# A change to a kernel

A Trainium2 kernel in raw Bass. Each change is traced through the code before it is run; then its result is given, and at the end why.

## The inputs

From the reference program:

~~~python
D_MODEL = 2048
BATCH = 1
SEQ = 256
DEPTH = 1
CHUNK = 64
EPS = 1e-6
RW_HEADS = 16
RW_HEAD_DIM = 64
RW_WIDTH = RW_HEADS * RW_HEAD_DIM
RW_DECAY_RANK = 64
RW_ICL_RANK = 64
RW_GATE_RANK = 160
RW_GN_EPS = 64e-5
RW_SPLITS = (RW_WIDTH, RW_WIDTH, RW_WIDTH, RW_DECAY_RANK, RW_ICL_RANK, RW_GATE_RANK)
RW_IN = 3 * RW_WIDTH + RW_DECAY_RANK + RW_ICL_RANK + RW_GATE_RANK
SA_HEADS = 16
SA_HEAD_DIM = 64
SA_WIDTH = SA_HEADS * SA_HEAD_DIM
SA_SCALE = SA_HEAD_DIM ** -0.5
KV_RANK = 256
IDX_HEADS = 8
IDX_DIM = 64
IDX_SCALE = (IDX_HEADS * IDX_DIM) ** -0.5
TOPK_MAX = 256
Q_BLOCK = 128
REL_BUCKETS = 32
REL_MAX_DIST = 1024
N_BRANCHES = 2
IN_SPLITS = (RW_IN, SA_WIDTH, KV_RANK, IDX_HEADS * IDX_DIM, IDX_DIM, IDX_HEADS, N_BRANCHES * D_MODEL)
IN_TOTAL = RW_IN + SA_WIDTH + KV_RANK + IDX_HEADS * IDX_DIM + IDX_DIM + IDX_HEADS + N_BRANCHES * D_MODEL
PEER_HEADS = 8
PEER_KEYS = 128
PEER_EXPERTS = PEER_KEYS * PEER_KEYS
PEER_QDIM = 256
PEER_HALF = PEER_QDIM // 2
def setup_inputs(seed=0):
    out = dict(first_inputs(seed))
    for name, value in second_inputs(seed + 1).items():
        if name != "x":
            out[name + "_2"] = value
    return out
def setup_inputs(seed=0):
    import zlib
    import numpy as np
    out = dict(_drawn_inputs(seed))
    spreads = {}
    factors = {'ln_x_w': 2.918,
     'kv_norm_g': 3.665,
     'a_out_norm_w_2': 4.53,
     'kv_norm_w_2': 4.888,
     'kv_f_bias_2': 2.699,
     'k_norm_w_2': 8.0,
     'b_norm_w_2': 4.749,
     'b_q_norm_w_2': 8.0,
     'b_out_norm_w_2': 6.084}
    for name, (base, spread) in spreads.items():
        noise = np.random.default_rng([zlib.crc32(name.encode()), seed]).standard_normal(out[name].shape)
        drawn = base * np.exp(spread * noise) if base else spread * noise
        out[name] = __import__('jax').numpy.asarray(drawn.astype(out[name].dtype))
    for name, factor in factors.items():
        out[name] = (out[name] * factor).astype(out[name].dtype)
    return out
~~~

## The kernel

This version passes the check below. Parts that the changes do not touch are left out, as marked.

~~~python
import math
import numpy as np
P = 128
T = 256
NT = T // P
D = 2048
KC = D // P
UNIT = 2048
SLOTS = 4
EPS = 1e-6
NEG = -1e30
TAKEN = -2e30
# ... lines 13 to 25 left out
C_IK = C_IW + 8
PW = C_KV + 512
SA_SCALE = 64 ** -0.5
IDX_SCALE = (8 * 64) ** -0.5
TOPK = 64
PK = 128
PH = 8
PT = 16
HH = 16
LEV = 7
FSCALE = 128 ** -0.5
STREAM = [("w_in", 19), ("br_b", 2), ("br_a", 2), ("w_out", 4), ("wq", 4), ("u_b", 16), ("u_a", 16), ("v", 32),
          ("a_in", 16), ("a_out", 4), ("kv", 8), ("b_in", 8), ("b_out", 4)]
GROUP = {}
_g = 0
for _n, _k in STREAM:
    GROUP[_n] = _g
    _g += _k
GROUPS = _g
HK = PK // 2
LEAD = 6
def v_expert(p):
    if p < LEAD:
        return False, p
    if p >= 2 * HK - LEAD:
# ... lines 51 to 56 stand in the diff
    large = exact + (np.log(np.maximum(n, 1).astype(np.float32) / np.float32(exact))
                     / np.float32(math.log(1024 / exact)) * np.float32(nb - exact)).astype(np.int32)
    return (rel > 0) * nb + np.where(n < exact, n, np.minimum(large, nb - 1))
def constants():
    u, t = np.meshgrid(np.arange(P), np.arange(P), indexing="ij")
    same = u // CH == t // CH
    f = lambda m: m.astype(np.float32)
    c = {}
    c["ident"] = f(u == t)
    c["strict"] = f(same & (u < t))
    c["incl"] = f(same & (u <= t))
    c["suffix"] = f(same & (u > t))
    c["chunk"] = f(np.arange(P)[:, None] // CH == np.arange(NCH)[None])
    c["iota"] = f(t)
    c["token"] = np.arange(P, 2 * P, dtype=np.float32)[:, None]
    c["anti"] = f(u + t == P - 1)
    c["tri"] = f(u <= t)
    c["ones"] = np.ones((P, P), np.float32)
    p, j, tt = np.meshgrid(np.arange(P), np.arange(8), np.arange(16), indexing="ij")
    c["unit_x"] = f(tt == 8 * (p // 64) + j).reshape(P, P)
    c["offm"] = f(same & (u % CH < 16) & (t % CH >= 16))
    c["blockm"] = f(u // 16 == t // 16)
    c["i2"] = f(np.arange(P)[:, None] % HD == np.arange(HD)[None])
    tg = np.arange(P)[::-1, None, None] + P * np.arange(NT)[None, :, None]
    s = np.arange(T)[None, None]
# ... lines 82 to 99 left out
def build(nc, dram, consts):
# ... lines 101 to 110 left out
    def S(name):
        if name not in sems:
            sems[name] = nc.alloc_semaphore(name)
        return sems[name]
    def older():
        kept = ("landed", "hi", "lo", "unit_used", "psum_free", "prev_in", "gate_out", "mb_out", "L_in", "T_out", "T_in", "X0_in")
# ... lines 117 to 132 left out
    PS = nc.alloc_psum_tensor("PS", (P, 8, 512), F32)
    lo_w = [over(f"lo_w{i}", (P, UNIT), F32R, bump[0] + i * UNIT * 4) for i in range(SLOTS)]
    ring = [sb(f"ring{i}", (P, UNIT)) for i in range(SLOTS)]
# ... lines 136 to 160 left out
    def stream(sp, name):
        g0, n = GROUP[name], dict(STREAM)[name]
# ... lines 163 to 165 left out
        with sp.Fori(g0, g0 + n) as g:
            for s in range(SLOTS):
                sp.wait_ge(S("unit_used"), g * SLOTS + s + 1)
                sp.dma_start(ring[s][:], wst[ds(g * SLOTS + SLOTS + s, 1)].rearrange("a p f -> p (a f)"))\
                    .then_inc(S(f"landed{s}"), 16)
    chunks = [0]
    HALF = UNIT // 2
    def split_hi(a, g, s):
        a.wait_ge(S(f"landed{s}"), g * 16 + 16)
        a.copy(hi_w[s][:, 0:HALF], ring[s][:, 0:HALF]).then_inc(S(f"hi{s}"), 1)
        a.copy(hi_w[s][:, HALF:UNIT], ring[s][:, HALF:UNIT]).then_inc(S(f"hi{s}"), 1)
    def split_lo(v, g, s):
        v.wait_ge(S(f"hi{s}"), g * 2 + 1)
        v.tensor_tensor(lo_w[s][:, 0:HALF], ring[s][:, 0:HALF], hi_w[s][:, 0:HALF].bitcast(F32), ALU.subtract)
        v.wait_ge(S(f"hi{s}"), g * 2 + 2)
        v.tensor_tensor(lo_w[s][:, HALF:UNIT], ring[s][:, HALF:UNIT], hi_w[s][:, HALF:UNIT].bitcast(F32), ALU.subtract)\
            .then_inc(S(f"lo{s}"), 1)
    def dense(t, name, n, kc, a_T, at=0):
        g0 = GROUP[name] + (at if kc == 16 else at // 2)
        n0 = chunks[0]
        def one(j, c, free):
# ... lines 187 to 189 left out
            for q in range(kc // 4):
                slot = q if kc == 16 else 2 * c + q
                g = j * 2 + (g0 + c) if kc == 16 else j + g0
                t.wait_ge(S(f"lo{slot}"), g + 1)
# ... lines 194 to 204 left out
        if n // 2 > 1:
            with t.Fori(1, n // 2) as j:
# ... lines 207 to 210 left out
    def begin(eng, split, name, kc, skip=0):
        for q in range(skip, kc // 4):
            split(eng, GROUP[name], q)
    def evac(eng, split, name, n, kc, tiles, f, at=0, first=True, last=True,
             before=None, after=None, ending=None, free=True, skip=0, lead=0):
        per = kc // 4
        u0 = GROUP[name] * SLOTS + at * per
# ... lines 218 to 240 left out
        if first:
            begin(eng, split, name, kc, skip)
        pairs = n // 2
        looped = pairs - 1 if last and n % 2 == 0 else pairs
        if looped > 1:
            with eng.Fori(0, looped) as j:
                one(j, 0)
                one(j, 1)
        elif looped == 1:
# ... lines 250 to 254 left out
        if n % 2:
            one(pairs, 0, not last)
    def to(dst, off=0):
# ... lines 258 to 333 left out
    UPK, TAIL = slice(0, 65), slice(96, P)
# ... lines 335 to 388 left out
    with nc.Block() as block:
        @block.sync
        def _(sp):
# ... lines 392 to 413 left out
            def gups(hf):
# ... lines 415 to 417 left out
                sp.dma_start(up[TAIL, 0, :], dram["gate_up"][P:P + 32, hf * HC:(hf + 1) * HC]).then_inc(S("gup_in"), 16)
# ... lines 419 to 454 left out
            for c in range(4):
                cs = slice(c * 512, (c + 1) * 512)
                sp.dma_start(x[:, :, cs], x_rows[:, :, cs]).then_inc(S(f"x_in{c}"), 16)
                sp.dma_start(ring[c][:], wst[c]).then_inc(S(f"landed{c}"), 16)
# ... lines 459 to 466 left out
            for u in range(LASTU):
                sp.wait_ge(S("unit_used"), u + 1)
                sp.dma_start(ring[u % SLOTS][:], wst[u + SLOTS]).then_inc(S(f"landed{u % SLOTS}"), 16)
# ... lines 470 to 504 left out
                if u in (74, 76, 80, 82):
                    gate_b((74, 76, 80, 82).index(u))
# ... lines 507 to 509 left out
                if u in (84, 85, 87, 89):
                    mix_back((84, 85, 87, 89).index(u))
            sp.wait_ge(S("x_back"), 16)
        @block.tensor
        def _(t):
            def quarter(u, g):
# ... lines 516 to 519 left out
                elif u < OUT:
# ... lines 521 to 526 left out
                if g == 0:
                    t.wait_ge(S(f"lo{slot}"), u // SLOTS + 1)
# ... lines 529 to 582 left out
            def index(tt):
                t.wait_ge(S("iq_T"), 1)
                t.wait_ge(S("vv_sb"), 2)
                if tt:
                    t.wait_ge(S("idx_relu"), 1)
                w = P * (tt + 1)
                for h in range(8):
                    r = slice(64 * (h % 2), 64 * (h % 2) + 64)
                    at = h // 2 * w
                    bk = (3 if tt and h % 2 == 0 else 5 + (1 - tt) * (h % 2)) + at // 512
                    m = nc.tensor.matmul(PS[:, bk, at % 512:at % 512 + w], iqT[r, h // 2, tt * P:(tt + 1) * P],
                                         ikT[r, 0:w], start=True, stop=True)
                m.then_inc(S("idx_ps"), 1)
# ... lines 596 to 703 left out
            def gates_up(n):
# ... lines 705 to 710 left out
                mm_(PS[:, b, :], zT[TAIL, 0, i, :], up[TAIL, 0, :], start=False, stop=True).then_inc(S("gt_ps"), 1)
            def first(n):
# ... lines 713 to 811 left out
            for u in range(LASTU):
# ... lines 813 to 827 left out
                if b in (11, 12):
                    index(b - 11)
# ... lines 830 to 839 left out
                for g in range(4):
# ... lines 841 to 846 left out
                    if (u, g) in TURN_AT:
                        turn_y(TURN_AT.index((u, g)))
# ... lines 849 to 865 left out
                    for n in due(u, g, 10.25):
                        first(n)
# ... lines 868 to 877 left out
        def _(a):
            hi = lambda u: split_hi(a, u // SLOTS, u % SLOTS)
# ... lines 880 to 978 left out
            hi(0)
            first_chunk(1)
            hi(1)
            hi(2)
            first_chunk(2)
            hi(3)
            first_chunk(3)
            first_squares(0)
            for U in range(1, LASTU + 1):
# ... lines 988 to 995 left out
                if q == 3 and u < WIN:
# ... lines 997 to 999 left out
                    elif m == 1:
                        a.wait_ge(S("bline_out"), 16)
                        arrive(m, iqr, "iq_in")
                    elif m <= 3:
                        arrive(m, qr[m - 2], "q_in")
                    elif m <= 10:
# ... lines 1006 to 1042 left out
                if u == 33:
# ... lines 1044 to 1046 left out
                    a.copy(zT[TAIL, 0], PS[TAIL, 4, 256:512].rearrange("p (t c) -> p t c", t=NT))
# ... lines 1048 to 1050 left out
                if 4 <= u + 3 < OUT + 5:
                    hi(u + 3)
# ... lines 1053 to 1071 left out
                for g in range(4):
# ... lines 1073 to 1100 left out
                    if (U, g) in TURN_AT:
                        turned_y(TURN_AT.index((U, g)))
# ... lines 1103 to 1172 left out
        def _(v):
            lo = lambda u: split_lo(v, u // SLOTS, u % SLOTS)
# ... lines 1175 to 1235 left out
            def shift(m, k):
# ... lines 1237 to 1244 left out
                elif k == 1:
# ... lines 1246 to 1423 left out
            for c in range(4):
                if c:
                    lo(c - 1)
# ... lines 1427 to 1436 left out
            for U in range(1, LASTU + 1):
# ... lines 1438 to 1462 left out
                elif WIN + 5 <= u < OUT and (u - WIN) % 2:
# ... lines 1464 to 1475 left out
                if u + 3 < OUT + 5:
                    lo(u + 3)
# ... lines 1478 to 1544 left out
    O0, N0 = GROUP["w_out"] * SLOTS, chunks[0]
# ... lines 1546 to 1549 left out
    with nc.Block() as block:
        @block.sync
        def _(sp):
            sp.dma_start(gcol[:], dram["norm_ffn_g"]).then_inc(S("wo_gain"), 16)
            for w in range(FIRST, LAST):
                sp.wait_ge(S("unit_used"), O0 + w + 1)
                sp.dma_start(ring[w % SLOTS][:], wst[O0 + w + SLOTS]).then_inc(S(f"landed{w % SLOTS}"), 16)
# ... lines 1557 to 1559 left out
        def _(t):
            def unit(w):
# ... lines 1562 to 1566 left out
                t.wait_ge(S(f"lo{q}"), (O0 + w) // SLOTS + 1)
# ... lines 1568 to 1589 left out
        def _(a):
            hi = lambda w: split_hi(a, (O0 + w) // SLOTS, w % SLOTS)
            for w in (5, 6):
                hi(w)
            for w in range(FIRST, LAST):
# ... lines 1595 to 1599 left out
                if w + SLOTS < LAST + 2:
                    hi(w + SLOTS)
        @block.vector
        def _(v):
            lo = lambda w: split_lo(v, (O0 + w) // SLOTS, w % SLOTS)
# ... lines 1605 to 1620 left out
            for w in (5, 6):
                lo(w)
            v.wait_ge(S("wo_gain"), 16)
            for w in range(FIRST, LAST):
# ... lines 1625 to 1628 left out
                if w + SLOTS < LAST + 2:
                    lo(w + SLOTS)
# ... lines 1631 to 1642 left out
    sc = x[:].rearrange("p t (k n) -> p t k n", n=PK)
# ... lines 1644 to 1665 left out
    AHEAD = 6
    act_b = R3[:].rearrange("p k t -> p (k t)").rearrange("p (s c) -> p s c", s=AHEAD)
    tab_b = both_x[:].rearrange("p a k t -> p (a k t)").bitcast(F32).rearrange("p (t i) -> p t i", i=HK)
    act_dram = scratch("act_dram", (HK, P, T))
    act_cells = bass.AP(act_dram.tensor, 0, [[1, HK * P * T], [1, 1]])
    raw, row_at, cell_at = (over(n, (P, PK), dt, small_at + 8192 + i * PK * 4)
                            for i, (n, dt) in enumerate((("raw", F32), ("row_at", U32), ("cell_at", U32))))
    weight = route[:, 1, 2].rearrange("p h k -> p (h k)")
    one, two = (route[:, 1, k].rearrange("p h k -> p (h k)") for k in range(2))
    rows = {"x0": x[:, 0, :], "h1": lanes(hot1), "h2": lanes(hot2), "g0": GG[:, 0:8, :].rearrange("p i t -> p (i t)")}
    x1 = x[:, 1, :]
    assert XQ == after_r3 + 2 * NT * D * 4
    xq = hot2.rearrange("p a q c -> p (a q c)")
    qjunk = over("qjunk", (P, D), F32, small_at)
    Q0, QN, QF = GROUP["wq"] * SLOTS, 16, 3
    qx_at = lambda i: (i // 4, slice(4 * (i % 4), 4 * (i % 4) + 4))
    XF = (5, 6, 7, 8, 9, 10, 11, 12)
    KEYS_T, KEYS_S = (8, 10, 12), (9, 11, 13)
    fgain = hot1.rearrange("p a q c -> p (a q c)")
    junk = hot2.rearrange("p a q c -> p (a q c)")
    W0, A0 = GROUP["u_b"] * SLOTS, GROUP["a_in"] * SLOTS
    EARLY = 3
    tile = lambda tt: slice(tt * P, (tt + 1) * P)
    NB, NB0 = T // 8, P // 8
    ROUTED, STEADY = 37, 36
    AT = [40 * KC + 364 * j // NB for j in range(NB)]
    AT_UNIT = [at // KC for at in AT]
    at_unit = lambda i: [j for j in range(NB) if AT_UNIT[j] == i]
# ... lines 1694 to 1700 stand in the diff
    adds_v = lambda p: list(range(ADDS_U + ADDS_V * min(p, SPAN_V) // SPAN_V, ADDS_U + ADDS_V * min(p + 1, SPAN_V) // SPAN_V))
    add_tick = {s: i for i in range(HK) for s in adds_u(i)} | {s: HK + p for p in range(VB) for s in adds_v(p)}
    G0_FROM, X0_UNTIL = ADDS_U + 12, PK - 16
    row_of, row_turn, row_before, last = {}, {}, {}, {"x0": -1, "h1": -1, "h2": -1}
    turns = {n: 0 for n in rows}
    for s in range(PK):
        if s == G0_FROM:
            last["g0"] = -1
        if s == X0_UNTIL:
            x0_done = last.pop("x0")
        n = min(last, key=lambda k: (last[k], k != "x0", k))
        turns[n] += 1
        row_of[s], row_turn[s], row_before[s], last[n] = n, turns[n], last[n], s
    fetch_tick = {s: add_tick[row_before[s]] + 1 if row_before[s] >= 0 else (ADD0 if s < 3 else add_tick[s] - 6) for s in range(PK)}
    fetches = lambda tick: [s for s in range(3, PK) if fetch_tick[s] == tick]
    assert all(fetch_tick[s] < add_tick[s] for s in range(3, PK)) and sorted(add_tick) == list(range(PK))
    X0_BACK = add_tick[x0_done] - HK + 3
    CELLS = 32
    with nc.Block() as block:
        @block.sync
        def _(sp):
            def refill(g0, n):
                with sp.Fori(g0, g0 + n) as g:
                    for s in range(SLOTS):
                        sp.wait_ge(S("unit_used"), g * SLOTS + s + 1)
                        sp.dma_start(ring[s][:], wst[ds(g * SLOTS + SLOTS + s, 1)].rearrange("a p f -> p (a f)"))\
                            .then_inc(S(f"landed{s}"), 16)
# ... lines 1728 to 1731 left out
            for w in range(QF, QN):
                sp.wait_ge(S("unit_used"), Q0 + w + 1)
                sp.dma_start(ring[w % SLOTS][:], wst[Q0 + w + SLOTS]).then_inc(S(f"landed{w % SLOTS}"), 16)
            def refill_unit(w):
                g, s = divmod(w, SLOTS)
                sp.wait_ge(S("unit_used"), W0 + w + 1)
                sp.dma_start(ring[s][:], wst[W0 + SLOTS + w]).then_inc(S(f"landed{s}"), 16)
# ... lines 1739 to 1742 left out
            def load_act(k):
                s = k % AHEAD
                sp.dma_start(act_b[:, s, :], act_dram[k][:, 0:P]).then_inc(S(f"act_in{s}"), 16)
            with sp.Fori(0, STEADY // SLOTS) as j:
                for s in range(SLOTS):
                    sp.wait_ge(S("unit_used"), j * SLOTS + (W0 + s + 1))
                    sp.dma_start(ring[s][:], wst[ds(j * SLOTS + (W0 + SLOTS + s), 1)].rearrange("a p f -> p (a f)"))\
                        .then_inc(S(f"landed{s}"), 16)
# ... lines 1751 to 1763 left out
            refill(GROUP["u_a"], 1)
# ... lines 1765 to 1767 left out
            for k in range(AHEAD):
                load_act(k)
            refill(GROUP["u_a"] + 1, HK // SLOTS - 1)
# ... lines 1771 to 1773 left out
            for p in range(VB):
                refill_unit(VB + p)
                sparse, k = v_expert(p)
                if sparse and k + AHEAD < HK:
                    load_act(k + AHEAD)
# ... lines 1779 to 1781 left out
                if p == LAST_A - 4:
                    for dst, name in ((gcol[:], "a_norm_w"), (gcol2[:], "norm_final_w")):
                        sp.dma_start(dst, dram[name]).then_inc(S("xa_col"), 16)
                if p == LAST_A + 1:
                    sp.wait_ge(S("added"), PK)
                    sp.dma_start(fgain[:], bcast("norm_final_g")).then_inc(S("fgain"), 16)
            for u in range(EARLY):
                sp.wait_ge(S("unit_used"), A0 + u + 1)
                sp.dma_start(ring[u][:], wst[A0 + SLOTS + u]).then_inc(S(f"landed{u}"), 16)
        @block.tensor
        def _(t):
            def u_unit(g, s, ua, between=()):
                t.wait_ge(S("gelu_free"), g * 4 + (ua * HK + s + 1))
                t.wait_ge(S(f"lo{s}"), g + (GROUP[("u_b", "u_a")[ua]] + 1))
# ... lines 1796 to 1803 left out
            def burst(j):
                t.wait_ge(S("hot"), j + 1)
                t.wait_ge(S("gated"), j + 1)
                if j >= 2:
                    t.wait_ge(S("G_copy"), j - 1)
                    t.wait_ge(S("staged"), min(j - 1, NB0))
                for q in range(8):
                    m = nc.tensor.matmul(PS[:, 4 + 2 * (j % 2) + q // 4, q % 4 * PK:(q % 4 + 1) * PK], hot1[:, j % 2, q, :], hot2[:, j % 2, q, :],
                                         start=True, stop=True)
                m.then_inc(S("G"), 1)
            def v_products(g, s, tt, c, first=False, last=False):
                for p, (ga, wa) in enumerate(((hi_g, hi_w), (hi_g, lo_w), (lo_g, hi_w))):
                    m = nc.tensor.matmul(PS[:, 4 * tt + c, :], ga[:, s, tt * P:(tt + 1) * P],
                                         wa[s][:, c * 512:(c + 1) * 512], start=first and p == 0, stop=last and p == 2)
                return m
            def v_dense(g, s, first=False, last=False):
                t.wait_ge(S(f"lo{s}"), g + (GROUP["v"] + 1))
                t.wait_ge(S("g_lo"), g * 4 + (s + 1))
                for tt in (1, 0):
                    if first:
                        if tt:
                            t.wait_ge(S("G_copy"), NB)
                            t.wait_ge(S("staged"), NB0)
                        else:
                            t.wait_ge(S("gelu_free"), 2 * HK + 4)
                    for c in range(4):
                        m = v_products(g, s, tt, c, first, last and tt == 1)
# ... lines 1831 to 1836 stand in the diff
                for c in range(4):
                    m = v_products(g, s, 0, c, False, last)
                    if last and c < 3:
                        m.then_inc(S("v_bank"), 1)
                m.then_inc(S("unit_used"), 1)
            def q_unit(w):
                m, q = divmod(w, SLOTS)
                if q == 0 and m >= 2:
                    for tt in range(NT):
                        t.wait_ge(S(f"psum_free{tt}"), chunks[0] + m - 1)
                t.wait_ge(S(f"lo{q}"), (Q0 + w) // SLOTS + 1)
                for tt in range(NT):
                    for k in range(4):
                        kk = q * 4 + k
                        for p, (xa, wa) in enumerate(((hi_q, hi_w), (hi_q, lo_w), (lo_q, hi_w))):
                            mm = nc.tensor.matmul(PS[:, 2 * (m % 2) + tt, :], xa[:, kk, tt * P:(tt + 1) * P], wa[q][:, k * 512:(k + 1) * 512],
                                                  start=(kk == 0 and p == 0), stop=(kk == KC - 1 and p == 2))
                mm.then_inc(S("unit_used"), 1)
            def turn_normed(i):
                tt, r = qx_at(i)
                t.wait_ge(S("xf_normed"), tt + 1)
                if i >= 2:
                    t.wait_ge(S("xf_lo"), i - 1)
                for k in range(4):
                    at = (r.start + k) * P
                    m = nc.tensor.transpose(PS[:, 4 + i % 2, k * P:(k + 1) * P], xq[:, at:at + P], ident[:])
# ... lines 1863 to 1880 left out
            for w in range(QF, QN):
                q_unit(w)
                if w in XF:
                    turn_normed(XF.index(w))
                if w in KEYS_T:
                    turn_queries(KEYS_T.index(w))
                if w in KEYS_S:
                    key_scores(KEYS_S.index(w))
            t.wait_ge(S("xf_lo"), 8)
            for s in range(SLOTS):
                if s % 2 == 0:
                    for tt in range(NT):
                        t.wait_ge(S(f"psum_free{tt}"), chunks[0] + 3 + s // 2)
                u_unit(0, s, 0)
                if s == 0:
                    turn_queries(3)
                if s == 1:
                    key_scores(3)
            with t.Fori(1, STEADY // SLOTS) as g:
                for s in range(SLOTS):
                    u_unit(g, s, 0)
            for i in range(STEADY, HK):
                u_unit(i // 4, i % 4, 0, at_unit(i))
                if i == ROUTED:
                    for tt in range(NT):
                        t.wait_ge(S("route"), tt + 1)
                        for k in range(3):
                            m = nc.tensor.transpose(PS[:, 4 + tt, k * P:(k + 1) * P], route[:, tt, k].rearrange("p h k -> p (h k)"), ident[:])
                        m.then_inc(S("route_ps"), 1)
# ... lines 1910 to 1922 stand in the diff
                    if c >= 2:
                        t.wait_ge(S("xa_lo"), 2 * (c - 2) + tt + 1)
                    for k in range(4 * c, 4 * c + 4):
                        m = nc.tensor.transpose(PS[:, 4 + 2 * (c % 2) + tt, (k % 4) * P:(k % 4 + 1) * P], x[:, tt, k * P:(k + 1) * P], ident[:])
                    m.then_inc(S("xa_turn"), 1)
            def a_unit(u):
                t.wait_ge(S(f"lo{u}"), A0 // SLOTS + 1)
                t.wait_ge(S("xa_lo"), 2 * u + 2)
                for tt in range(NT):
                    for k in range(4):
                        kk = u * 4 + k
                        for p, (xa, wa) in enumerate(((hi_x, hi_w), (hi_x, lo_w), (lo_x, hi_w))):
                            m = nc.tensor.matmul(PS[:, tt, :], xa[:, kk, tile(tt)], wa[u][:, k * 512:(k + 1) * 512],
                                                 start=(kk == 0 and p == 0), stop=False)
                m.then_inc(S("unit_used"), 1)
            turn_next(0)
            turn_next(1)
            a_unit(0)
            turn_next(2)
            turn_next(3)
            a_unit(1)
            a_unit(2)
# ... lines 1945 to 1954 stand in the diff
                if sparse:
                    a.wait_ge(S("gb_mul"), k + 1)
                    a.copy(hi_g[:, p % SLOTS, 0:P], act_b[:, k % AHEAD, :]).then_inc(S("g_hi"), 1)
                else:
                    a.wait_ge(S("gg_mul"), k + 1)
                    a.copy(hi_g[:, p % SLOTS, :], GG[:, k, :]).then_inc(S("g_hi"), 1)
            def gate(j):
                a.wait_ge(S("hot"), j + 1)
                for q in range(8):
                    m = a.mul(hot2[:, j % 2, q, :], hot2[:, j % 2, q, :], R3[:, 2, 8 * j + q:8 * j + q + 1])
                a.drain().then_inc(S("gated"), 1)
            def stage(j):
                if j >= 2:
                    a.wait_ge(S(f"other_out{j % 2}"), 16 * (j // 2))
                a.wait_ge(S("G_copy"), j + 1)
                b = 4 + 2 * (j % 2)
                a.copy(staged[:, j % 2], PS[:, b:b + 2, :].rearrange("p b (n i) -> p (b n) i", i=PK)[:, :, 0:HK])
                a.drain().then_inc(S("staged"), 1)
            def queries(c):
                for tt in range(NT):
                    a.wait_ge(S("pq_ps"), 2 * c + tt + 1)
                    a.copy(qT_[:, 4 * c:4 * c + 4, tt * P:(tt + 1) * P], PS[:, 6 + tt, :].rearrange("p (k c) -> p k c", k=4))\
                        .then_inc(S("pq_sb"), 1)
            def scores_in(c):
                if c == 0:
# ... lines 1980 to 1984 left out
            a.nop().then_inc(S("gelu_free"), 4)
# ... lines 1986 to 1991 left out
            for w in range(QF, QN):
# ... lines 1993 to 1997 left out
                if w in XF:
                    i = XF.index(w)
# ... lines 2000 to 2002 left out
                if w in KEYS_T:
                    queries(KEYS_T.index(w))
                if w in KEYS_S:
                    scores_in(KEYS_S.index(w))
                if 7 <= w + SLOTS < QN:
                    split_hi(a, (Q0 + w + SLOTS) // SLOTS, w % SLOTS)
                elif QN <= w + SLOTS < QN + 3:
                    hi(w + SLOTS - QN)
            queries(3)
            hi(3)
            scores_in(3)
            for w in range(2 * HK):
# ... lines 2015 to 2024 left out
                elif w >= HK + SLOTS:
                    a.wait_ge(S("gg_mul"), w - HK - SLOTS + 1)
                a.wait_ge(S("unit_used"), W0 + w + 1)
                a.activation(act_stage(w), PS[:, w % SLOTS, 0:T], ACT.Gelu).then_inc(S("gelu_free"), 1)
                if w:
                    hi(w + SLOTS - 1)
# ... lines 2031 to 2040 left out
            for p in range(VB):
                if p + 2 < VB:
                    high(p + 2)
                hi(VB + p + SLOTS - 1)
# ... lines 2045 to 2060 left out
            hi(4 * HK + 3)
            for tt in range(NT):
                a.wait_ge(S("x_normed"), tt + 1)
                squares(tt, 1)
        @block.gpsimd
        def _(g):
            def fetch(s):
                n = row_of[s]
                if row_before[s] >= 0:
                    g.wait_ge(S("added"), row_before[s] + 1)
                elif n == "g0":
                    g.wait_ge(S("unit_used"), W0 + VB + LEAD + 2 * (7 - LEAD) + 2)
                elif n in ("h1", "h2"):
                    g.wait_ge(S("G"), NB)
                g.indirect_dma_start(rows[n], None, dram["v_rows"], bass.IndirectOffsetOnAxis(ap=row_at[:, s:s + 1], axis=0),
                                     bounds_check=HK * P - 1, oob_is_err=False).then_inc(S(f"row_{n}"), 16)
            def cell(s):
                g.indirect_dma_start(raw[:, s:s + 1], None, act_cells, bass.IndirectOffsetOnAxis(ap=cell_at[:, s:s + 1], axis=0),
                                     bounds_check=HK * P * T - 1, oob_is_err=False).then_inc(S(f"cells{s // CELLS}"), 16)
            def lo(w):
                split_lo(g, (W0 + w) // SLOTS, w % SLOTS)
            for w in range(HK):
                lo(w)
                if w == 48:
                    g.wait_ge(S("row_at"), 1)
                    fetch(0)
            for s in (1, 2):
# ... lines 2088 to 2112 stand in the diff
                all_ = iota[:].unsqueeze(1).broadcast_to((P, 8, PK))
                if j >= 2:
                    v.wait_ge(S("G"), j - 1)
                v.tensor_tensor(hot2[:, j % 2], all_, wide(1), ALU.is_equal)
                v.tensor_tensor(hot1[:, j % 2], all_, wide(0), ALU.is_equal)
                v.drain().then_inc(S("hot"), 1)
            def copied(j):
                if j == 0:
                    for s in range(SLOTS):
                        v.wait_ge(S(f"act_out{s}"), 16 * (AT_UNIT[0] // SLOTS))
                v.wait_ge(S("G"), j + 1)
                b = 4 + 2 * (j % 2)
                got = PS[:, b:b + 2, :].rearrange("p b (n i) -> p (b n) i", i=PK)
                v.tensor_copy(GG[:].rearrange("p i t -> p t i")[:, 8 * j:8 * j + 8, :], got[:, :, HK:PK])
                v.drain().then_inc(S("G_copy"), 1)
            def places():
                v.tensor_scalar(two, two, float(PK), None, ALU.mult)
                v.drain()
                v.tensor_tensor(one, one, two, ALU.add)
                v.drain()
                v.tensor_scalar(cell_at[:], one, float(T), token[:], ALU.mult, ALU.add)
                v.memset(raw[:], 0.0)
                v.drain()
                v.tensor_copy(row_at[:], one)
                v.drain().then_inc(S("row_at"), 1)
            def weigh(n):
                cs = slice(n * CELLS, n * CELLS + CELLS)
                v.wait_ge(S(f"cells{n}"), 16 * CELLS)
                v.tensor_tensor(weight[:, cs], weight[:, cs], raw[:, cs], ALU.mult)
                v.drain()
            def add_row(s):
                n = row_of[s]
                if s == 0:
                    v.wait_ge(S("x_again"), 16)
                v.wait_ge(S(f"row_{n}"), 16 * row_turn[s])
                v.scalar_tensor_tensor(out=x1, in0=rows[n], scalar=weight[:, s:s + 1], in1=x1, op0=ALU.mult, op1=ALU.add)
                v.drain().then_inc(S("added"), 1)
            def times_a(i):
                v.wait_ge(S("gelu_free"), HK + i + 5)
                v.tensor_tensor(GG[:, i, :], GG[:, i, :], act_stage(HK + i), ALU.mult).then_inc(S("gg_mul"), 1)
            def times_b(k):
                if k == 0:
                    v.wait_ge(S("tab_in"), 16)
                v.wait_ge(S(f"act_in{k % AHEAD}"), 16 * (k // AHEAD) + 16)
                o = act_b[:, k % AHEAD, :]
# ... lines 2158 to 2163 stand in the diff
            for w in (5, 6):
                split_lo(v, (Q0 + w) // SLOTS, w % SLOTS)
            v.wait_ge(S("xf_sq"), 1)
            v.reciprocal(rstat[:, 4:6], rstat[:, 2:4])
            v.drain().then_inc(S("xf_rstd"), 1)
            for w in range(QF, QN):
                m, q = divmod(w, SLOTS)
                if q == 3:
                    v.wait_ge(S("unit_used"), Q0 + w + 1)
                    v.tensor_scalar(Q[:, 0, m * 512:(m + 1) * 512], PS[:, 2 * (m % 2), :], rstat[:, 4:5], None, ALU.mult)\
                        .then_inc(S("psum_free0"), 1)
                if w in (XF[0] - 2, XF[4] - 1):
                    tt = (XF[0] - 2, XF[4] - 1).index(w)
                    if tt:
                        v.wait_ge(S("xf_turn"), 4)
                    v.tensor_scalar(xq, x[:, tt, :], rstat[:, 4 + tt:5 + tt], None, ALU.mult)
                    v.drain().then_inc(S("xf_normed"), 1)
                if w in XF:
                    i = XF.index(w)
                    tt, r = qx_at(i)
                    cs = slice(tt * P, (tt + 1) * P)
                    v.wait_ge(S("xf_turn"), i + 1)
                    v.tensor_tensor(xT[:, r, cs], PS[:, 4 + i % 2, :].rearrange("p (k c) -> p k c", k=4),
                                    gcol[:, r].unsqueeze(2).broadcast_to((P, 4, P)), ALU.mult).then_inc(S("xf_T"), 1)
                    v.wait_ge(S("xf_hi"), i + 1)
                    v.tensor_tensor(lo_x[:, r, cs], xT[:, r, cs], hi_x[:, r, cs].bitcast(F32), ALU.subtract).then_inc(S("xf_lo"), 1)
# ... lines 2190 to 2225 left out
                    v.tensor_tensor(oneh, ppf[:, c].unsqueeze(3).broadcast_to((P, PH, PT, PT)),
                                    iota[:, 0:PT].unsqueeze(1).unsqueeze(1).broadcast_to((P, PH, PT, PT)), ALU.is_equal)
                    v.drain()
                    v.tensor_tensor(oneh, oneh, i2[:, :, c, :].unsqueeze(2).broadcast_to((P, PH, PT, PT)), ALU.mult)
                    v.drain()
                    v.tensor_reduce(route[:, tt, c], oneh, X, ALU.add)
                v.wait_ge(S("top_exp"), tt + 1)
                v.tensor_reduce(zsum[:, 0, :], route[:, tt, 2], X, ALU.add)
                v.drain()
                v.reciprocal(zsum[:, 1, :], zsum[:, 0, :])
                v.drain()
                v.tensor_tensor(route[:, tt, 2], route[:, tt, 2], zsum[:, 1, :].unsqueeze(2).broadcast_to((P, PH, PT)), ALU.mult)
                v.drain().then_inc(S("route"), 1)
            v.wait_ge(S("R3"), 1)
            build(0)
            build(1)
            places()
            for i in range(ROUTED, HK):
                for j in at_unit(i):
                    copied(j)
                    if j + 2 < NB:
                        build(j + 2)
            lo(HK)
            lo(HK + 1)
            for i in range(HK):
# ... lines 2251 to 2258 stand in the diff
                    v.drain()
                    v.wait_ge(S("other_out0"), 8 * NB0)
                    v.wait_ge(S("other_out1"), 8 * NB0)
                    low(0)
                    low(1)
            times_a(HK - 1)
            v.drain()
            for p in range(VB):
                if p + 3 < VB and v_expert(p + 3)[0]:
                    times_b(v_expert(p + 3)[1])
                    v.drain()
                if p + 2 < VB:
# ... lines 2271 to 2276 stand in the diff
                    for c in range(4):
                        v.wait_ge(S("v_bank"), c + 1)
                        o = x1[:, c * 512:(c + 1) * 512]
                        v.tensor_tensor(o, o, PS[:, 4 + c, :], ALU.add).then_inc(S("x_added"), 1)
            v.wait_ge(S("x_again"), 32)
            for c in range(4):
                if c < 3:
                    v.wait_ge(S("v_bank"), 4 + c + 1)
                else:
                    v.wait_ge(S("unit_used"), W0 + 2 * VB)
                o = x[:, 0, c * 512:(c + 1) * 512]
                v.tensor_tensor(o, o, PS[:, c, :], ALU.add).then_inc(S("x_added"), 1)
            v.drain()
            def turned_next(c):
                r = slice(4 * c, 4 * c + 4)
                for tt in range(NT):
                    v.wait_ge(S("xa_turn"), 2 * c + tt + 1)
                    v.tensor_tensor(xT[:, r, tile(tt)], PS[:, 4 + 2 * (c % 2) + tt, :].rearrange("p (k c) -> p k c", k=4),
                                    gcol[:, r].unsqueeze(2).broadcast_to((P, 4, P)), ALU.mult).then_inc(S("xa_T"), 1)
                for tt in range(NT):
                    v.wait_ge(S("xa_hi"), 2 * c + tt + 1)
                    v.tensor_tensor(lo_x[:, r, tile(tt)], xT[:, r, tile(tt)], hi_x[:, r, tile(tt)].bitcast(F32), ALU.subtract)\
                        .then_inc(S("xa_lo"), 1)
            def rstd(tt, k):
                v.wait_ge(S("xa_sq"), 2 * k + tt + 1)
# ... lines 2302 to 2308 left out
            lo(4 * HK + 2)
# ... lines 2310 to 2317 left out
            lo(4 * HK + 3)
# ... lines 2319 to 2373 left out
    U0, N0 = GROUP["a_in"] * SLOTS, chunks[0]
# ... lines 2375 to 2391 left out
    with nc.Block() as block:
        @block.sync
        def _(sp):
# ... lines 2395 to 2397 left out
            for u in range(EARLY, LASTU):
                sp.wait_ge(S("unit_used"), U0 + u + 1)
                sp.dma_start(ring[u % SLOTS][:], wst[U0 + u + SLOTS]).then_inc(S(f"landed{u % SLOTS}"), 16)
# ... lines 2401 to 2407 left out
        def _(t):
            def unit(u):
                m, q = divmod(u, SLOTS)
                t.wait_ge(S(f"lo{q}"), (U0 + u) // SLOTS + 1)
# ... lines 2412 to 2415 left out
                for tt in range(NT):
                    if u == KU:
                        t.wait_ge(S("psum_free1"), N0 + KU // SLOTS - 1)
                    elif q == 0 and 2 * m + tt >= 3:
# ... lines 2420 to 2459 left out
            def weights(n):
# ... lines 2461 to 2465 left out
                at = lambda l, c: PS[c, 5 + l // 4, (l % 4) * P + c.start:(l % 4) * P + c.stop]
                for l in range(top):
                    half = 1 << l
                    late = lambda ap: ap.rearrange("p (b z) -> p b z", z=2 * half)[:, :, half:2 * half]
                    for c in HALVES:
                        nc.tensor.matmul(late(at(l, c)), Ek[:, l, c], late(Eq[:, l, c]), start=True, stop=True)
                nc.tensor.matmul(PS[0:64, 5 + top // 4, (top % 4) * P + 64:(top % 4 + 1) * P], Ek[:, top, 0:64], Eq[:, top, 64:P], start=True, stop=True)
                for c in HALVES:
                    m = nc.tensor.matmul(at(LEV, c), qkT[:, n % 2, 1, c], qkT[:, n % 2, 0, c], start=True, stop=True)
# ... lines 2475 to 2527 left out
        def _(a):
            hi = lambda u: split_hi(a, (U0 + u) // SLOTS, u % SLOTS)
# ... lines 2530 to 2533 left out
            def arrive(m):
# ... lines 2535 to 2541 left out
                elif kind == 1:
# ... lines 2543 to 2547 left out
            def forget(c, k):
# ... lines 2549 to 2557 left out
                elif k == 3:
# ... lines 2559 to 2561 left out
                elif k == 5:
# ... lines 2563 to 2601 left out
            hi(4)
            hi(5)
# ... lines 2604 to 2608 left out
            for u in range(EARLY, LASTU):
# ... lines 2610 to 2627 left out
                if u == EARLY:
                    hi(6)
# ... lines 2630 to 2632 left out
                if u + SLOTS < SPLIT:
                    hi(u + SLOTS)
# ... lines 2635 to 2665 left out
        def _(v):
            both = lambda ap: ap.unsqueeze(1).broadcast_to((P, NT, 512))
            lo = lambda u: split_lo(v, (U0 + u) // SLOTS, u % SLOTS)
            def forget(c, k):
# ... lines 2670 to 2675 left out
                elif k == 2:
# ... lines 2677 to 2682 left out
                elif k == 4:
# ... lines 2684 to 2687 left out
                elif k == 5:
                    v.drain()
                    v.tensor_tensor(kk[:], lu[:], lt[:], ALU.subtract)
                elif k == 6:
# ... lines 2692 to 2714 left out
            def weigh(c):
                v.wait_ge(S(f"row_in{c % 2}"), 16 * (c // 2) + 48)
                for tt in range(NT):
                    for h in range(4 * c, 4 * c + 4):
                        hs_ = slice(h * P, (h + 1) * P)
                        n = tt * HH + h
                        v.scalar_tensor_tensor(out=hq[:, tt, hs_], in0=hq[:, tt, hs_], scalar=hst[:, 2, n:n + 1],
                                               in1=row[c % 2][:, (h - 4 * c) * P:(h - 4 * c + 1) * P], op0=ALU.mult, op1=ALU.mult)
                v.drain().then_inc(S("h_weighed"), 1)
# ... lines 2724 to 2759 left out
            lo(4)
            lo(5)
# ... lines 2762 to 2774 left out
            for u in range(EARLY, LASTU):
# ... lines 2776 to 2789 left out
                if u == 50:
                    rstd(0, 3, 1)
                    weigh(0)
                if u in (52, 56):
                    weigh({52: 1, 56: 2}[u])
                if u == 61:
                    rstd(3, 1, 2)
                    weigh(3)
                if u == EARLY:
                    lo(6)
# ... lines 2800 to 2802 left out
                if u == 51:
                    lo(u - 1 + SLOTS)
                if u + SLOTS < SPLIT and u != 50:
                    lo(u + SLOTS)
# ... lines 2807 to 2838 left out
    KU0, U0, N0 = GROUP["kv"] * SLOTS, GROUP["b_in"] * SLOTS, chunks[0] + 8
# ... lines 2840 to 2852 left out
    with nc.Block() as block:
        @block.sync
        def _(sp):
# ... lines 2856 to 2858 left out
            for w in range(KB, KL):
                sp.wait_ge(S("unit_used"), KU0 + w + 1)
                sp.dma_start(ring[w % SLOTS][:], wst[KU0 + w + SLOTS]).then_inc(S(f"landed{w % SLOTS}"), 16)
# ... lines 2862 to 2873 left out
        def _(t):
            def unit(u):
# ... lines 2876 to 2879 left out
                t.wait_ge(S(f"lo{q}"), (U0 + u) // SLOTS + 1)
# ... lines 2881 to 2937 left out
            def unit_kv(w):
# ... lines 2939 to 2942 left out
                t.wait_ge(S(f"lo{q}"), (KU0 + w) // SLOTS + 1)
# ... lines 2944 to 3005 left out
        def _(a):
            hi = lambda u: split_hi(a, (U0 + u) // SLOTS, u % SLOTS)
# ... lines 3008 to 3090 left out
            for u in range(LASTU):
# ... lines 3092 to 3114 left out
                if u + SLOTS < LASTU:
                    hi(u + SLOTS)
# ... lines 3117 to 3125 left out
        def _(v):
            lo = lambda u: split_lo(v, (U0 + u) // SLOTS, u % SLOTS)
# ... lines 3128 to 3260 left out
            for u in range(LASTU):
# ... lines 3262 to 3280 left out
                if u in FINISH:
                    c = FINISH.index(u)
# ... lines 3283 to 3297 left out
                if u + SLOTS < LASTU:
                    lo(u + SLOTS)
# ... lines 3300 to 3304 left out
def layout(inputs):
# ... lines 3306 to 3310 left out
    u = a["peer_u"][0].reshape(PK, PK, KC, P).transpose(1, 3, 2, 0).reshape(PK, P, UNIT)
    vv = a["peer_v"][0].reshape(PK, PK, D).transpose(1, 0, 2)
    kv = a["kv_w_2"]
    parts = [*(dense_units(m) for m in w_in), dense_units(a["w_branch_dsa"][0]), dense_units(a["w_branch_rwkv"][0]),
             dense_units(a["w_out"][0]), dense_units(a["w_peer_query"][0]), u, *(vv[i if sparse else HK + i][None] for sparse, i in map(v_expert, range(PK)))]
# ... lines 3316 to 3357 left out
~~~

## The check

Each version is built for the chip and then run in the instruction-level simulator with its race detector on. The run must end, and the outputs must be finite and agree with the reference within bounds. A version can fail by a data race, a semaphore race, a deadlock, NaN or inf, wrong values, a read of memory that it has not written, or a refusal by the build. The simulator fills memory that was never written with NaN and refuses most reads of bytes that still belong to an earlier tile. The race detector takes semaphore waits and drains, with what follows from them, as order. Queue order serves between TensorE's matmuls and transposes, except in the row-tile case below; on another engine it does not order a compute instruction's write after an earlier compute instruction's read, whatever the distance. It also counts as data races, when nothing orders them, two engines on one PSUM bank and 32-partition quadrant, reads included; two matmuls from different row tiles of one tiling mode into one bank and quadrant; and two Pool instructions in which different Q7 cores both read or both write the same 16 partitions, the cores being counted from each operand's start partition. A wait on an engine's compute instruction covers its earlier compute instructions. Most reads of SBUF or PSUM bytes last written under another tensor's name are refused, padding included.

## Change 1, to the kernel above

~~~diff
--- before.py
+++ after.py
@@ -51,6 +51,8 @@
         return True, p - HK
     k = (p - LEAD) // 2
     return ((p - LEAD) % 2 == 0, k) if (p - LEAD) % 2 == 0 else (False, LEAD + k)
+def v_whole(p):
+    return v_expert(p)[0]
 def rel_bucket(rel):
     nb, exact = 16, 8
     n = np.abs(rel)
@@ -1694,7 +1696,7 @@
     UA, VB = HK, 2 * HK
     LAST_A, LAST_V = VB - LEAD - 1, VB - 1
     act_stage = lambda w: (act_early if w < AT_UNIT[0] else act_late)[:, w % SLOTS, :]
-    ADD0, ADDS_U = 10, HK - 10
+    ADD0, ADDS_U = 14, HK - 14
     ADDS_V = PK - ADDS_U
     SPAN_V = LAST_A - 2
     adds_u = lambda i: [i - ADD0] if i >= ADD0 else []
@@ -1831,6 +1833,15 @@
                         if last and tt == 1:
                             m.then_inc(S("v_bank"), 1)
                 m.then_inc(S("unit_used"), 1)
+            def v_whole_half(g, s, k, last=False):
+                t.wait_ge(S(f"landed{s}"), g * 16 + (GROUP["v"] * 16 + 16))
+                t.wait_ge(S("g_lo"), g * 4 + (s + 1))
+                for c in range(4):
+                    m = nc.tensor.matmul(PS[:, c, :], act_b[:, k % AHEAD, :], ring[s][:, c * 512:(c + 1) * 512],
+                                         start=False, stop=last)
+                    if last and c < 3:
+                        m.then_inc(S("v_bank"), 1)
+                m.then_inc(S("unit_used"), 1)
             def v_half(g, s, last=False):
                 t.wait_ge(S(f"lo{s}"), g + (GROUP["v"] + 1))
                 t.wait_ge(S("g_lo"), g * 4 + (s + 1))
@@ -1910,13 +1921,20 @@
             with t.Fori(0, HK // SLOTS) as g:
                 for s in range(SLOTS):
                     u_unit(g, s, 1)
+            def v_unit(g, p, **mark):
+                sparse, k = v_expert(p)
+                if v_whole(p):
+                    v_whole_half(g, p % SLOTS, k, **mark)
+                else:
+                    (v_half if sparse else v_dense)(g, p % SLOTS, **mark)
+            ROUND, TAIL = 3 * SLOTS, 3 * SLOTS
             for p in range(2 * SLOTS):
-                (v_half if v_expert(p)[0] else v_dense)(p // SLOTS, p % SLOTS, **({"first": True} if p == 0 else {}))
-            with t.Fori(2, (VB - 2 * SLOTS) // SLOTS) as g:
-                for s in range(SLOTS):
-                    (v_half if v_expert(2 * SLOTS + s)[0] else v_dense)(g, s)
-            for p in range(VB - 2 * SLOTS, VB):
-                (v_half if v_expert(p)[0] else v_dense)(p // SLOTS, p % SLOTS, **({"last": True} if p in (LAST_A, LAST_V) else {}))
+                v_unit(p // SLOTS, p, **({"first": True} if p == 0 else {}))
+            with t.Fori(0, (VB - TAIL - 2 * SLOTS) // ROUND) as n:
+                for i in range(ROUND):
+                    v_unit(n * 3 + (2 + i // SLOTS), 2 * SLOTS + i)
+            for p in range(VB - TAIL, VB):
+                v_unit(p // SLOTS, p, **({"last": True} if p in (LAST_A, LAST_V) else {}))
             def turn_next(c):
                 t.wait_ge(S("x_added"), 4 + c + 1)
                 for tt in range(NT):
@@ -1945,10 +1963,15 @@
         @block.scalar
         def _(a):
             def hi(w):
-                if w < 4 * HK + SLOTS:
+                if VB <= w < 2 * VB and v_whole(w - VB):
+                    a.nop().then_inc(S(f"hi{w % SLOTS}"), 2)
+                elif w < 2 * VB + SLOTS:
                     split_hi(a, (W0 + w) // SLOTS, w % SLOTS)
             def high(p):
                 sparse, k = v_expert(p)
+                if v_whole(p):
+                    a.nop().then_inc(S("g_hi"), 1)
+                    return
                 if p < SLOTS:
                     a.wait_ge(S("gg_mul"), HK - SLOTS + p + 1)
                 a.wait_ge(S("unit_used"), W0 + VB + p - 3)
@@ -2088,25 +2111,23 @@
                 fetch(s)
             for s in range(SLOTS):
                 g.wait_ge(S(f"act_out{s}"), 16 * (HK // SLOTS))
-            for s in range(2 * CELLS):
+            for s in range(CELLS):
                 cell(s)
-            for i in range(ADD0, HK):
+            for i in range(ADD0 - 2, HK):
                 for s in fetches(i):
                     fetch(s)
-                at = 2 * CELLS + 4 * (i - ADD0)
-                for s in range(at, min(at + 4, PK)):
+                at = CELLS + 2 * (i - ADD0 + 2)
+                for s in range(at, min(at + 2, PK)):
                     cell(s)
-            lo(VB)
-            lo(VB + 2)
             for p in range(VB):
                 for s in fetches(HK + p):
                     fetch(s)
-                if p % 2 and p + SLOTS - 1 < VB:
-                    lo(VB + p + SLOTS - 1)
         @block.vector
         def _(v):
             def lo(w):
-                if HK <= w < VB or VB <= w < 2 * VB and w % 2 or 2 * VB <= w < 2 * VB + SLOTS:
+                if VB <= w < 2 * VB and v_whole(w - VB):
+                    v.nop().then_inc(S(f"lo{w % SLOTS}"), 1)
+                elif HK <= w < 2 * VB + SLOTS:
                     split_lo(v, (W0 + w) // SLOTS, w % SLOTS)
             def build(j):
                 wide = lambda k: R3[:, k, 8 * j:8 * j + 8].unsqueeze(2).broadcast_to((P, 8, PK))
@@ -2158,6 +2179,9 @@
                 v.tensor_tensor(o, o, tab_b[:, :, k], ALU.mult).then_inc(S("gb_mul"), 1)
             def low(p):
                 sparse, k = v_expert(p)
+                if v_whole(p):
+                    v.nop().then_inc(S("g_lo"), 1)
+                    return
                 v.wait_ge(S("g_hi"), p + 1)
                 src, w = (act_b[:, k % AHEAD, :], P) if sparse else (GG[:, k, :], T)
                 v.tensor_tensor(lo_g[:, p % SLOTS, 0:w], src, hi_g[:, p % SLOTS, 0:w].bitcast(F32), ALU.subtract).then_inc(S("g_lo"), 1)
@@ -2251,8 +2275,8 @@
                 lo(HK + i + SLOTS - 2)
                 if i:
                     times_a(i - 1)
-                if i in (9, 12, 36, 38):
-                    weigh((9, 12, 36, 38).index(i))
+                if i in (ADD0 - 1, 36, 52):
+                    weigh((ADD0 - 1, 36, 52).index(i))
                 for s in adds_u(i):
                     add_row(s)
                 if i == HK - 1:
@@ -2271,6 +2295,8 @@
                     low(p + 2)
                 if p < VB - 1:
                     lo(VB + p + SLOTS - 1)
+                if p == 5:
+                    weigh(3)
                 for s in adds_v(p):
                     add_row(s)
                 if p == LAST_A + 1:
~~~

### Trace

1. Hunks in order.
 - `v_whole(p)` is added. It equals the sparse flag.
 - `ADD0, ADDS_U` go from 10, HK-10 to 14, HK-14.
 - Tensor gains `v_whole_half`, which reads `act_b` and `ring[s]` into banks 0-3 and uses `landed`, `g_lo`, `v_bank` and `unit_used`.
 - The Tensor V loop is now 8 units, then a Fori with rounds of 12, then a tail of 12.
 - Scalar `hi`/`high` replace splits of whole units by nops on `hi{s}` (+2) and `g_hi`.
 - Pool issues 32 cells early and then 2 per tick. It loses `lo(VB)`, `lo(VB + 2)` and its odd-p `lo`.
 - Vector `lo` takes all units from HK on, with nops for whole ones. `low` becomes a nop for whole ones.
 - `weigh` moves to ticks 13, 36 and 52, and to p == 5.

2. Which units are whole? HK=64, VB=128, LEAD=6. p=0..5 are dense. For 6..121, even p is sparse with k=(p-6)/2 and odd p is dense with k up to 63. p=122..127 are sparse with k=58..63. LAST_A=121 and LAST_V=127.

3. Loop arithmetic on Tensor. The Fori has (128-12-8)/12 = 9 trips, covering p=8..115, and the tail covers 116..127. For n=4, i=5: p=8+48+5=61, group 15; the code gives 4*3+(2+1)=15, slot 13%4=1=61%4. The Python `k` comes from p=8+i. A round adds 12 to p and 6 to k, so `k % AHEAD` is invariant, and the sparse flag keeps its parity through p=115. The name `TAIL` is local to this function, and the outer slice is used in an earlier block. The indices are right.

4. Operands of the new matmul. `act_b` is 128 partitions by 128 tokens, and `ring[s]` is 128 by 512 per call. Both are SBUF and the output is one bank each. It uses `start=False` onto banks 0-3, which the `first` unit p=0 opened for tt=0. `landed` is waited at g*16 + GROUP["v"]*16+16, the same value `split_hi` uses. Nothing here is illegal.

5. Can `act_b` be overwritten early? Sync issues `load_act(k + AHEAD)` after `refill_unit(VB + p)`, which waits `unit_used` at W0+VB+p+1. That increment sits on unit p's last matmul, which covers the reads. Is `times_b` finished before the matmul? For p=6, `times_b` is issued at Vector p=3 followed by `v.drain()`, and `low(6)`'s nop comes at p=4. The Trainium skill's PSUM page warns that a nop's increment can fire with engine work in flight, but the drain in between closes this one.

6. Cells and rows. Pool issues 32 cells, then 2 per tick over ticks 12..63, up to 104, capped by the 96 that are needed. All 128 are issued before the V loop. Vector's `weigh(0)` at i=13 precedes add s=0 at i=14. `weigh(1)` at 36 precedes s=32 at i=46. `weigh(2)` at 52 precedes s=64, which falls in the V loop. `weigh(3)` at p=5 precedes s=96: 50+78*p/119 reaches 96 near p=70. These hold.

7. Split ownership. Before the change Vector skipped even units of V, and Pool did `lo(VB)`, `lo(VB + 2)` and then, for odd p, `lo(VB + p + 3)` = VB+4, VB+6 and so on. Which Vector calls now cover them?
 - `lo(HK)`, `lo(HK+1)`.
 - `lo(HK + i + SLOTS - 2)` for i=0..63: HK+2 at i=0, VB at i=62, VB+1 at i=63.
 - `lo(VB + p + SLOTS - 1)` for p=0..126: VB+3 up to 2*VB+1.
 - `lo(4 * HK + 2)` and `lo(4 * HK + 3)`.
 Unit VB+2 is called by nobody.

8. Could a left-out line hold it? Hunk `-2251,8` starts with this `lo` and ends at `if i == HK - 1:`. The printed lines follow: drain, two waits, `low(0)`, `low(1)`, `times_a(HK - 1)`, drain, and the p loop with its guard. Then hunk `-2271,6` covers the rest of the body down to `if p == LAST_A + 1:`. No unseen line lies between unit VB+1 and unit VB+3. A call later than that would also be out of turn.

9. First effect. Unit p=2 is dense: `v_dense(0, 2)` waits `lo2` at GROUP["v"]+1. After unit 126 (slot 2), `lo2` holds GROUP["v"], so Tensor stalls. Does Vector get to the next `lo2` increment? At p=0..2 it needs `g_hi` 3, 4, 5. `high(4)` waits `unit_used` W0+VB+1, met by unit 0. `lo(VB+4)` needs landed0, which follows unit 0. `lo(VB+5)` follows unit 1. At p=3, `high(5)` needs W0+VB+2, met by unit 1; then `lo(VB+6)` is a whole-unit nop and increments `lo2`. Tensor passes and comes to `lo_w[2]`, which shares its bytes with `ring[2]` and so holds unit VB+2's weights unsplit, last written under another tensor's name: a read of the kind that the simulator refuses. No order is missing for those bytes.

10. Remaining count. Slot 2 has no dense unit after p=2, since p%4==2 is always sparse from 6 on. No earlier wait sees the shortfall. Every later `lo2` value stays one low. After unit 2*VB-2 (p=126), `lo2` = A0//SLOTS - 1. `lo(4 * HK + 2)` runs `split_lo` once and brings it to A0//SLOTS.

11. The consumer: `a_unit(2)` does `t.wait_ge(S(f"lo{u}"), A0 // SLOTS + 1)`. It needs one more increment. The next `lo2` increment belongs to `lo(6)` in the following block, and that needs ring slot 2 refilled after `unit_used` A0+3, which is `a_unit(2)`'s own increment. The wait can never be met.

12. The Scalar side, as a check. `hi(w + SLOTS - 1)` with w=127 gives VB+2, so `hi2` is complete and Vector does not stop there. A secondary doubt: the nop for unit VB+8 adds 2 to `hi0` after only a wait on unit 3, and that wait may not cover the copies of unit VB+4, issued right after `high(3)`. By the PSUM page's nop warning that increment might overtake them. This is possible on some schedules, not certain.

13. Weighing. The missing `lo(VB + 2)` on Vector gives a certain shortfall of one on `lo2`, and with it a wait in `a_unit(2)` that nothing meets. The `hi0` nop ordering is a possible semaphore race, and wrong values need the run to end. The forecast is a hang.

Verdict before the run: it deadlocks (chance of passing: 3 in 100).

### Result

The version failed with a semaphore race.

~~~text
SemaphoreRace: Activation (I-13624) increments semaphore 157:g_hi from 6 to 7 and is not ordered after DVE (I-16646)'s wait for it >= 3, which can be met by Activation (I-13603) (incremented it to 3) and also by this update: on hardware the wait may pass after either.
~~~

## Trying a fix

Activation I-13624 is the nop of `high(6)`, raising `g_hi` from 6 to 7. I-13603 is the copy of `high(2)`, which raised it to 3, and DVE I-16646 is the wait of `low(2)` for 3. The added early return skips the `unit_used` wait, and a nop does not wait for copies in flight. So update 7 is ordered neither after that wait nor after the increments it counts. A repair that keeps this increment on `g_hi` can supply either of the two; a drain carrying the increment orders it after every earlier copy. The nops on `hi`, `lo` and `g_lo` have the same slip (step 12 doubts `hi0`), so all four change. The count of `lo2` in steps 7 to 11 also holds: dense unit VB+2 has no `split_lo`, so `lo2` ends one short. Vector can do it between VB+1 and VB+3.

~~~diff
--- before.py
+++ after.py
@@ -1965,5 +1965,6 @@
             def hi(w):
                 if VB <= w < 2 * VB and v_whole(w - VB):
-                    a.nop().then_inc(S(f"hi{w % SLOTS}"), 2)
+                    a.drain().then_inc(S(f"hi{w % SLOTS}"), 1)
+                    a.drain().then_inc(S(f"hi{w % SLOTS}"), 1)
                 elif w < 2 * VB + SLOTS:
                     split_hi(a, (W0 + w) // SLOTS, w % SLOTS)
@@ -1971,5 +1972,5 @@
                 sparse, k = v_expert(p)
                 if v_whole(p):
-                    a.nop().then_inc(S("g_hi"), 1)
+                    a.drain().then_inc(S("g_hi"), 1)
                     return
                 if p < SLOTS:
@@ -2127,5 +2128,5 @@
             def lo(w):
                 if VB <= w < 2 * VB and v_whole(w - VB):
-                    v.nop().then_inc(S(f"lo{w % SLOTS}"), 1)
+                    v.drain().then_inc(S(f"lo{w % SLOTS}"), 1)
                 elif HK <= w < 2 * VB + SLOTS:
                     split_lo(v, (W0 + w) // SLOTS, w % SLOTS)
@@ -2181,5 +2182,5 @@
                 sparse, k = v_expert(p)
                 if v_whole(p):
-                    v.nop().then_inc(S("g_lo"), 1)
+                    v.drain().then_inc(S("g_lo"), 1)
                     return
                 v.wait_ge(S("g_hi"), p + 1)
@@ -2287,4 +2288,5 @@
                     low(1)
             times_a(HK - 1)
+            lo(VB + 2)
             v.drain()
             for p in range(VB):
~~~

Each placeholder increment now follows all earlier work of its engine, and the totals stay 2 per unit on `hi` and 1 on the others. `lo(VB + 2)` needs only `hi2`, which Scalar supplies after its activation 127, itself free of later Vector work, so no cycle appears and `lo2` reaches `A0 // SLOTS + 1`. The remaining risk is a fault hidden behind the first: the float32 matmul of `act_b` joining the accumulation, or a left-out line tied to the old `ADD0`. A pass is likelier than not. Chance of passing: 76 in 100.

The patched version passed the check.

The run confirms that the version with all five edits passes; the patched version was not run on a chip. No edit was tested alone, so neither the `hi`, `lo` and `g_lo` drains nor `lo(VB + 2)` is proven needed by a run. For the `lo` nops in the V loop, "the same slip" says too much. From p=3 to p=123, `times_b` and its `v.drain()` run at every odd p, so a drain already stood between each dense unit's split and the next nop on its slot, at least four units later. The patch cures the fault and keeps the change. It makes Scalar and Vector finish their earlier work at each whole unit, and the second drain in `hi` adds nothing over one raising the count by 2.

## Why change 1 failed

An increment that a wait did not count is safe when it is ordered after that wait, or after the increments that the wait counted. Before the change `high(6)` had both: its `unit_used` wait for W0+VB+3 placed it after `low(2)`, and its copy followed the earlier copies.

On a chip the PSUM page's nop warning applies: the increment could stand in for `high(5)`'s copy and let `low(5)` read `hi_g` early.

The trace in hindsight. Step 9 listed "`high(5)` needs W0+VB+2" and stopped one call short of `high(6)`, whose branch has no wait. Asking which `low` had passed once W0+VB+2 is met gives `low(1)`, and no drain stood in for the missing wait.

Step 5 closed the `g_lo` nop with `v.drain()`. That is right for `times_b(0)`, and the drain in `add_row(51)` at p=3 covers `low(5)` before the nop of `low(6)`. The step did not ask about later units: at p=11 `adds_v(p)` is empty, so no drain follows `low(13)`, and the nop of `low(14)` may overtake that subtraction.

Step 12 raised the same kind of doubt on `hi0`, then called it "possible on some schedules". The detector judges missing order, not luck. Step 13 therefore ranked a hang in the later `a_unit(2)` above a race early in the V loop.

The missing `lo(VB + 2)` was counted correctly. The patched version adds it before the V loop, so it lacks that fault; the hang itself was not run.

To carry over. When work on one engine is replaced by a bare semaphore increment, check that the increment still follows either each pending lower wait on that semaphore or the increments which that wait counts. A nop behind unfinished engine work gives neither by itself, though a semaphore wait in front of it can; a drain gives the second when the counted increments come from its own engine.
